# A change to a kernel

A Trainium2 kernel in raw Bass. Each change is traced through the code before it is run; then its result is given, and at the end why.

## The inputs

From the reference program:

~~~python
D_MODEL = 1024
BATCH = 1
SEQ = 256
DEPTH = 1
DEC_BATCH = 8
DEC_SEQ = 8
PAST_LEN = 2048
PAGE_SIZE = 128
MIX_WIDTH = D_MODEL
MOBA_HEADS = 8
MOBA_HEAD_DIM = 64
D_MOBA = MOBA_HEADS * MOBA_HEAD_DIM
MOBA_BLOCK = 256
MOBA_TOPK = 3
Q_BLOCK = 32
ROPE_THETA = 500000.0
ROPE_DIMS = MOBA_HEAD_DIM // 4
GLA_HEADS = 4
GLA_DK = 64
GLA_DV = 128
D_GLA_K = GLA_HEADS * GLA_DK
D_GLA = GLA_HEADS * GLA_DV
GLA_GATE_RANK = 16
GLA_GATE_NORM = 16.0
GLA_CHUNK = 64
D_FF = 2816
N_SUBLAYERS = 3
ALPHA = (2.0 * DEPTH) ** 0.25
BETA = (8.0 * DEPTH) ** -0.25
LN_EPS = 1e-5
RMS_EPS = 1e-6
MIX_COLS = (D_MOBA, D_MOBA, D_MOBA, D_GLA_K, D_GLA_K, D_GLA, D_GLA, GLA_GATE_RANK)
MIX_SPLITS = tuple(int(s) for s in np.cumsum(MIX_COLS)[:-1])
D_MIX_IN = int(sum(MIX_COLS))
kernel_name = 'hybrid_moba_gla_macaron_step'
_drawn_inputs = setup_inputs
def setup_inputs(seed: int = 0) -> dict:
    key = jax.random.key(seed)
    ks = jax.random.split(key, 21)
    n_pages = PAST_LEN // PAGE_SIZE
    n_phys = (DEC_BATCH * n_pages * 5) // 4
    def nrm(k, shape, scale):
        return jax.random.normal(k, shape, jnp.float32) * scale
    page_table = jax.random.permutation(ks[5], n_phys)[:DEC_BATCH * n_pages]
    page_table = page_table.reshape(DEC_BATCH, n_pages).astype(jnp.int32)
    return {
        'x_prompt': nrm(ks[0], (BATCH, SEQ, D_MODEL), 1.0),
        'x_sample': nrm(ks[1], (DEC_BATCH, DEC_SEQ, D_MODEL), 1.0),
        'cache_k': nrm(ks[2], (DEPTH, n_phys, PAGE_SIZE, MOBA_HEADS, MOBA_HEAD_DIM), 1.0),
        'cache_v': nrm(ks[3], (DEPTH, n_phys, PAGE_SIZE, MOBA_HEADS, MOBA_HEAD_DIM), 1.0),
        'state_gla': nrm(ks[4], (DEPTH, DEC_BATCH, GLA_HEADS, GLA_DK, GLA_DV), 1.0),
        'page_table': page_table,
        'c_prompt': nrm(ks[6], (BATCH, D_MODEL), 1.0),
        'c_sample': nrm(ks[7], (DEC_BATCH, D_MODEL), 1.0),
        'w_ada': nrm(ks[8], (DEPTH, D_MODEL, 3 * N_SUBLAYERS * D_MODEL), 0.5 * D_MODEL ** -0.5),
        'b_ada': nrm(ks[9], (DEPTH, 3 * N_SUBLAYERS * D_MODEL), 0.01),
        'ln_g': 1.0 + nrm(ks[10], (DEPTH, N_SUBLAYERS, D_MODEL), 0.01),
        'ln_b': nrm(ks[11], (DEPTH, N_SUBLAYERS, D_MODEL), 0.01),
        'w_ffn1_in': nrm(ks[12], (DEPTH, D_MODEL, 2 * D_FF), D_MODEL ** -0.5),
        'w_ffn1_out': nrm(ks[13], (DEPTH, D_FF, D_MODEL), BETA * D_FF ** -0.5),
        'w_mix_in': nrm(ks[14], (DEPTH, D_MODEL, D_MIX_IN), D_MODEL ** -0.5),
        'w_gk_up': nrm(ks[15], (DEPTH, GLA_GATE_RANK, D_GLA_K), GLA_GATE_RANK ** -0.5),
        'b_gk': nrm(ks[16], (DEPTH, D_GLA_K), 0.1),
        'gla_norm_g': 1.0 + nrm(ks[17], (DEPTH, GLA_DV), 0.01),
        'w_mix_out': nrm(ks[18], (DEPTH, MIX_WIDTH, D_MODEL), BETA * MIX_WIDTH ** -0.5),
        'w_ffn2_in': nrm(ks[19], (DEPTH, D_MODEL, 2 * D_FF), D_MODEL ** -0.5),
        'w_ffn2_out': nrm(ks[20], (DEPTH, D_FF, D_MODEL), BETA * D_FF ** -0.5),
    }
def setup_inputs(seed=0):
    import zlib
    import numpy as np
    out = dict(_drawn_inputs(seed))
    spreads = {}
    factors = {'ln_g': 3.106, 'gla_norm_g': 200.0, 'cache_v': 15.89, 'ln_b': 5.512, 'cache_k': 4.979}
    for name, (base, spread) in spreads.items():
        noise = np.random.default_rng([zlib.crc32(name.encode()), seed]).standard_normal(out[name].shape)
        drawn = base * np.exp(spread * noise) if base else spread * noise
        out[name] = __import__('jax').numpy.asarray(drawn.astype(out[name].dtype))
    for name, factor in factors.items():
        out[name] = (out[name] * factor).astype(out[name].dtype)
    return out
~~~

## The kernel

This version passes the check below. Parts that the changes do not touch are left out, as marked.

~~~python
from contextlib import ExitStack
import numpy as np
import concourse.bass as bass
from concourse import mybir
F32 = mybir.dt.float32
F32R = mybir.dt.float32r
I32 = mybir.dt.int32
ALU = mybir.AluOpType
ACT = mybir.ActivationFunctionType
X_AXIS = mybir.AxisListType.X
P = 128
D = 1024
KT = D // P
S = 256
NB, T = 8, 8
NS = NB * T
N = S + NS
TILES = [(0, P), (P, P), (S, NS)]
FF = 2816
FC = FF // P
H, HD = 8, 64
HP = H // 2
# ... lines 23 to 37 left out
STORED_MIX = 6
WORK = 9088
NPAIR = NB // 2
RING = 16
GROUPS = RING // 4
QR = H * T
CQ, CK, CV, CQG, CKG, CVG, CGG = 0, 4, 8, 12, 14, 16, 20
NCH = 24
SLOT = 2048
# ... lines 47 to 52 stand in the diff
        return 32
    return 32 * sum(1 for m in range(n % R, n + 1, R) if not MO <= m < MO + 2)
def is_ada(n):
    return n < F1 or (F1 <= n < O1 and (n - F1) % 2 == 1) or A2 <= n < MI
ADA_AT = {n: m for m, n in enumerate([n for n in range(END) if is_ada(n)])}
PAIR_AT = [0, 2, 1, 3] + list(range(4, 18))
WSLOTS = [n for n in range(END) if not is_ada(n)]
WPOS = {n: i for i, n in enumerate(WSLOTS)}
PARTS = [0 if is_ada(n) else 1 for n in range(END)]
def wbuf(n):
    return WPOS[n] % 2
# ... lines 64 to 69 left out
def mix_fills(k):
    fills = []
    if 3 <= k <= 6:
        fills += [("po", k - 3)]
# ... lines 74 to 94 left out
PAGE_GROUPS = [("k", 0, j, bi) for j in range(4) for bi in range(2)]
# ... lines 96 to 112 left out
for _i in range(NPAIR):
    _m = 5 * _i + 3
    if _i + 1 < NPAIR:
        PAGE_GROUPS += [("k", _i + 1, j, bi) for j in range(2) for bi in range(2)]
# ... lines 117 to 119 left out
    PAGE_GROUPS += [("v", _i, g, 0) for g in range(4)]
    if _i + 1 < NPAIR:
        PAGE_GROUPS += [("k", _i + 1, 2, bi) for bi in range(2)]
    PAGE_GROUPS += [("v", _i, g, 1) for g in range(4)]
    FILLS += [("p", _i, q) for q in range(5)]
    if _i + 1 < NPAIR:
        PAGE_GROUPS += [("k", _i + 1, 3, bi) for bi in range(2)]
# ... lines 127 to 130 left out
GROUP_AT = {key: n for n, key in enumerate(PAGE_GROUPS)}
# ... lines 132 to 135 left out
def place_groups():
    queue, last, buf, before = [(MI + x) % R for x in range(R)] + [IN_H], {}, [], []
    for n in range(len(PAGE_GROUPS)):
# ... lines 139 to 153 left out
        _, i, j, bi, p = key
# ... lines 155 to 168 left out
def shape_constants():
    p = np.arange(P)
    parts = {}
    parts["ident"] = np.eye(P)
    parts["comb"] = (np.arange(NC)[None] == p[:, None] % 32).astype(float)
    parts["mean"] = np.full((P, P), 1.0 / D)
    parts["gmean"] = np.full((P, P), 1.0 / GV)
    parts["eps"] = np.full((P, 1), LN_EPS)
# ... lines 177 to 183 left out
    parts["rot"] = rot
# ... lines 185 to 192 left out
    parts["cos"], parts["sin"] = cos, sin
# ... lines 194 to 196 left out
    parts["causal"] = np.concatenate([c1, c2], 1)
# ... lines 198 to 203 left out
    parts["own"] = own.reshape(P, -1)
    f = np.arange(4 * HD)[None]
    parts["diag"] = ((f // P == bi_[:, None]) & (f // HD % 2 == hh_[:, None])).astype(float)
    f = np.arange(HP * 2 * T)[None]
    parts["sel"] = ((f // 16 == c_[:, None]) & (f // 8 % 2 == bi_[:, None]) & (f % 8 == t_[:, None])).astype(float)
    tie = (np.arange(NBLK)[None, :] < np.arange(NBLK)[:, None]).astype(float)
    parts["tie"] = np.broadcast_to(tie.reshape(1, -1), (P, NBLK * NBLK))
    reset = np.ones((P, N))
    reset[:, [0] + [S + T * b for b in range(NB)]] = 0.0
    parts["reset"] = reset
# ... lines 214 to 217 left out
    parts["gmask"] = np.stack(masks, 1).reshape(P, -1).astype(float)
    parts["bmask"] = (np.arange(NB)[None] == q // T).astype(float)
    at, out = {}, []
    w = 0
    for name, a in parts.items():
# ... lines 223 to 226 left out
CAT, CTAB = shape_constants()
# ... lines 228 to 235 left out
def layer_kernel(nc, a, o):
    ctx = ExitStack()
    with ctx:
# ... lines 239 to 243 left out
        def C(name, rows=P):
            lo, hi = CAT[name]
            return cst[0:rows, lo:hi]
        with ExitStack() as weights:
            raw = sb("raw", [P, R, SLOT], F32, weights)
            wh = sb("wh", [P, 2, SLOT], F32R, weights)
            wl = sb("wl", [P, 2, SLOT], F32R, weights)
        ring = sb("ring", [P, RING, 512])
        kT = sb("kT", [P, 2, HP, 512])
        prob = sb("prob", [P, PAST])
        PT = sb("PT", [P, NPAGE, P])
        X = sb("X", [P, KT, N])
        Z = sb("Z", [P, KT, N])
# ... lines 257 to 259 left out
        Hh = sb("Hh", [P, KT, N], F32R)
        Hl = sb("Hl", [P, KT, N], F32R)
# ... lines 262 to 276 left out
        Qz = sb("Qz", [P, NB, HP, 32])
        knew = sb("knew", [P, HP, NS])
        vnew = sb("vnew", [P, H * HD])
        with ExitStack() as ffn:
            Gh = sb("Gh", [P, FC, N], F32R, ffn)
            Gl = sb("Gl", [P, FC, N], F32R, ffn)
        with ExitStack() as ends:
            sq = sb("sq", [P, 2, 2, N], F32, ends)
            xn = sb("xn", [P, 3, D], F32, ends)
            crow = sb("crow", [NC, D], F32, ends)
            csig = sb("csig", [NC, D], F32, ends)
            prow = sb("prow", [NPRM, P], F32, ends)
            scaled = sb("scaled", [P, KT, N], F32, ends)
        with ExitStack() as mixer:
            M = sb("M", [P, NCH, N], F32, mixer)
            W = sb("W", [P, WORK], F32, mixer)
# ... lines 293 to 300 stand in the diff
                return v.rearrange("p (k f) -> p k f", k=KT)
            if kind == "ffn_out":
                return v[:, 0:11 * P].rearrange("p (k f) -> p k f", k=11)
            raise ValueError(kind)
        def raw_view(n):
            if n == MO:
                return M[:, :, :].rearrange("p c n -> p (c n)")[:, 0:SLOT]
            return W[:, 0:SLOT] if n == MO + 1 else raw[:, n % R, :]
        def landing(n):
            return landed_mo[n - MO] if MO <= n < MO + 2 else landed[n % R]
        def page_at(b, j):
            if b == IN_H:
                half = (pages_h, pages_l)[j // 2][:, HP:KT, :].rearrange("p c n -> p (c n)")
# ... lines 314 to 358 left out
        used = sem("used")
# ... lines 360 to 365 left out
        out_read = sem("out_read")
# ... lines 367 to 379 left out
        go_sq, go_r, go_o, go_hi, go_done = sem("go_sq"), sem("go_r"), sem("go_o"), sem("go_hi"), sem("go_done")
# ... lines 381 to 401 left out
        class At:
            def __init__(self, n0=0, i=0, step=0):
                self.n0, self.i = n0 + i * step, None
            def __call__(self, f, off=0):
                return f(self.n0 + off)
# ... lines 407 to 410 left out
        def _(sp):
# ... lines 412 to 415 left out
            mix_out = a["w_mix_out"].rearrange("(k p) f -> p k f", p=P)
            def wait_used(n):
                kind, i, g, bi = PAGE_GROUPS[n]
# ... lines 419 to 422 left out
            def wait_free(t):
                n = t.n0
                if n == MO:
                    wait_used(LAST_GROUP[IN_M])
                elif n == MO + 1:
                    wait_used(LAST_GROUP[IN_W])
                elif MO + 2 <= n < F2 + 2:
                    wait_used(LAST_GROUP[n % R])
                elif n >= R and is_ada(n - R):
                    sp.wait_ge(used, n - R + 1)
                elif n >= R:
                    sp.wait_ge(lo_ready, t(split_through, -R))
            def load_wide(t, src, c):
                c = c if isinstance(c, int) else sp.snap(c)
                dst = raw_view(t.n0).rearrange("p (k f) -> p k f", k=KT)
                wait_free(t)
                for ks in (slice(0, 4), slice(4, 8)):
                    sp.dma_start(dst[:, ks, :], src[:, ks, bass.ds(c, 256)]).then_inc(landing(t.n0), 16)
            def load_ada(n):
                turn, half = divmod(ADA_AT[n], 2)
                pair = PAIR_AT[turn]
                dst = raw[:, n % R, :].rearrange("p (k f) -> p k f", k=4)
                wait_free(At(n))
                for x in range(2):
                    sp.dma_start(dst[:, 2 * x:2 * x + 2, :],
                                 ada[:, 4 * half + 2 * x:4 * half + 2 * x + 2, 512 * pair:512 * pair + 512]
                                 ).then_inc(landed[n % R], 16)
            def load_ffn_in(t, src, c):
                c = c if isinstance(c, int) else sp.snap(c)
                dst = raw[:, t.n0 % R, :].rearrange("p (a k f) -> p a k f", a=2, k=KT)
                wait_free(t)
                for h in range(2):
                    sp.dma_start(dst[:, h, :, :], src[:, :, h, bass.ds(c, P)]).then_inc(landed[t.n0 % R], 16)
            def load_ffn_out(t, src, half, c):
                c = c if isinstance(c, int) else sp.snap(c)
                dst = raw[:, t.n0 % R, 0:11 * P].rearrange("p (k f) -> p k f", k=11)
                wait_free(t)
                for lo, hi in ((0, 6), (6, 11)):
                    sp.dma_start(dst[:, lo:hi, :], src[:, 11 * half + lo:11 * half + hi, bass.ds(c, P)]
                                 ).then_inc(landed[t.n0 % R], 16)
            def load_pages(n):
                kind, i, g, bi = PAGE_GROUPS[n]
# ... lines 465 to 470 left out
                if GROUP_BEFORE[n] is not None:
                    wait_used(GROUP_BEFORE[n])
                elif b == IN_H:
                    sp.wait_ge(used, MI + 12)
                elif b == IN_M:
                    sp.wait_ge(tp_filled, FILL_AT[("po", 3)] + 1)
# ... lines 477 to 501 left out
                    sp.dma_start(wgk[:, :], a["w_gk_up"]).then_inc(s_gla, 16)
                    sp.dma_start(pages[:, :], a["page_table"]).then_inc(s_pg, 16)
            for i in range(4):
                for j in range(4):
                    load_ffn_out(At(O1 + j, i, 4), ffn_out[0], j % 2, i * 256 + P * (j // 2))
            for k in range(6):
                load_ada(A2 + k)
            for n in range(12):
# ... lines 510 to 517 stand in the diff
            for i in range(5):
                for j in range(4):
                    load_ffn_in(At(F2 + 2 + j, i, 4), ffn_in[1], i * 512 + P * (2 + j))
            for i in range(4):
                for j in range(4):
                    load_ffn_out(At(O2 + j, i, 4), ffn_out[1], j % 2, i * 256 + P * (j // 2))
            for n, (half, t) in enumerate(Y_GROUPS):
                t0, tn = TILES[t]
                if n in Y_ON_ACT:
# ... lines 527 to 529 left out
                fs = slice(512 * half, 512 * half + 512)
                dst = o["y_prompt"][t0:t0 + tn, fs] if t < 2 else o["y_sample"][:, fs]
                sp.dma_start(dst, xn[0:tn, t, fs]).then_inc(y_stored, 16)
# ... lines 533 to 535 left out
        def _(pe):
            ident = C("ident")
            def wait_high(t):
                pe.wait_ge(hi_ready, t(split_through))
            def wait_low(t):
                pe.wait_ge(lo_ready, t(split_through))
            def product(out, t, high, low, xh, xl, start, stop, low_waited):
# ... lines 543 to 548 left out
                for k, w in enumerate(low):
                    m = pe.matmul(out, w, xh[k], start=False, stop=stop and k == last)
                return m
            def first_slot(t, kind, b0, s):
                vh, vl = split_view(wh, t.n0, kind), split_view(wl, t.n0, kind)
# ... lines 554 to 556 left out
                for h in range(2):
                    for k in range(KT):
# ... lines 559 to 561 left out
                        pe.matmul(B[b0 + h][:, 0:N], part(vh, h, k), Hh[:, k, :], start=(k == 0), stop=False)
                        pe.matmul(B[b0 + h][:, 0:N], part(vh, h, k), Hl[:, k, :], start=False, stop=False)
                wait_low(t)
                for h in range(2):
                    for k in range(KT):
                        m = pe.matmul(B[b0 + h][:, 0:N], part(vl, h, k), Hh[:, k, :], start=False, stop=(k == KT - 1))
                m.then_inc(used, 1)
            def pair_slot(t, kind, b0):
                vh, vl = split_view(wh, t.n0, kind), split_view(wl, t.n0, kind)
                wait_high(t)
                xh, xl = [Hh[:, k, :] for k in range(KT)], [Hl[:, k, :] for k in range(KT)]
                for h in range(2):
                    if kind == "ffn_in":
                        high, low = [vh[:, h, k, :] for k in range(KT)], [vl[:, h, k, :] for k in range(KT)]
                    else:
# ... lines 577 to 582 stand in the diff
                wait_high(t)
                ks = range(11 * half, 11 * half + 11)
                product(B[bank][:, 0:N], t, [vh[:, k, :] for k in range(11)], [vl[:, k, :] for k in range(11)],
                        [Gh[:, k, :] for k in ks], [Gl[:, k, :] for k in ks],
                        half == 0, half == 1, False).then_inc(used, 1)
            def ada_slot(n):
                pair, half = divmod(ADA_AT[n], 2)
                v = raw[:, n % R, :].rearrange("p (k f) -> p k f", k=4)
# ... lines 591 to 596 left out
                m.then_inc(used, 1)
# ... lines 598 to 604 left out
            def hidden_out(base, read):
                for i in range(4):
                    for j in range(4):
                        if j % 2 == 0:
                            pe.wait_ge(out_read, i * 2 + (read + j // 2 - 1))
# ... lines 610 to 629 left out
            def x_tile(k):
                if k == 2:
                    pe.wait_ge(out_read, 1)
# ... lines 633 to 660 left out
            for i in range(11):
                for j in range(2):
                    pe.wait_ge(out_read, i * 2 + (READ["F1"] + j - 1))
                    if i == 0 and j == 0:
                        first_slot(At(F1), "ffn_in", 0, 0)
                    else:
                        pair_slot(At(F1 + 4 * i + 2 * j), "ffn_in", 2 * j)
# ... lines 668 to 672 left out
            hidden_out(O1, READ["O1"])
# ... lines 674 to 683 left out
            pe.wait_ge(out_read, READ["MI"])
            def turn_bank(key):
                n, m = FILL_AT[key], BEFORE[FILL_AT[key]]
                if m is not None:
# ... lines 688 to 694 left out
            def wait_dve(key):
                pe.wait_ge(tp_dve, dve_through(FILL_AT[key]))
# ... lines 697 to 700 left out
            def turn_keys(i, j, bi):
                at = wait_pages(("k", i, j, bi))
                for p in range(4):
                    bank = turn_bank(("k", i, j, bi, p))
                    for c in range(HP):
                        m = pe.transpose(bank[:, c * P:(c + 1) * P], at[p][:, c * P:(c + 1) * P], ident)
                    m.then_inc(tp_filled, 1)
            def scores(i, j):
                if 4 * i + j >= 2:
                    pe.wait_ge(s_act, 4 * i + j - 1)
                for bi in range(2):
                    wait_act(("k", i, j, bi, 3))
                    wait_dve(("k", i, j, bi, 3))
                    for c in range(HP):
# ... lines 715 to 717 left out
            def own_scores(i):
                bank = turn_bank(("own", i))
                for bi in range(2):
                    for c in range(HP):
# ... lines 722 to 724 left out
            def turn_probs(i):
                for q in range(5):
                    bank = turn_bank(("p", i, q))
                    pe.wait_ge(exp_done, 9 * i + min(2 * q + 2, 9))
                    if q < 4:
                        for p in range(4):
                            at = (4 * q + p) * P
                            m = pe.transpose(bank[:, p * P:(p + 1) * P], prob[:, at:at + P], ident)
# ... lines 733 to 741 stand in the diff
                            wait_act(("p", i, g))
                        else:
                            wait_dve(("p", i, g))
                    if i >= 1 and g == 0:
                        pe.wait_ge(om_ready, i)
                    for p in range(4):
                        for c in range(HP):
# ... lines 749 to 754 stand in the diff
                                  vnew[:, c * P:(c + 1) * P], start=False, stop=True)
                m.then_inc(pv_out, 1)
            def pick_heads(i):
                bank = turn_bank(("pick", i))
                pe.wait_ge(om_ready, i + 1)
                for bi in range(2):
                    m = pe.matmul(bank[:, 0:HP * 2 * T], om[:, bi * P:(bi + 1) * P], C("sel"), start=(bi == 0),
                                  stop=(bi == 1))
                m.then_inc(tp_filled, 1)
            def prompt_scores(h):
                bank = turn_bank(("ps", h))
                rows = slice(HD * (h % 2), HD * (h % 2) + HD)
# ... lines 767 to 775 left out
            def prompt_values(c):
                bank = turn_bank(("po", c))
                wait_act(("pt", 2 * c + 1))
                for hh in range(2):
                    o_ = bank[HD * hh:HD * hh + HD, :]
                    vs, pT = slice((2 * c + hh) * HD, (2 * c + hh + 1) * HD), ppT[hh]
# ... lines 782 to 785 left out
            def level(lv):
# ... lines 787 to 789 left out
                for t in tiles:
                    t0 = TILES[t][0]
                    i0 = t0 if lv < 5 else P
                    for h in range(GH):
                        rows = slice(GK * (h % 2), GK * (h % 2) + GK)
# ... lines 795 to 799 left out
                if lv == 0:
                    banks = [turn_bank(("ga2", odd)) for odd in range(2)]
                    for h in range(GH):
                        rows = slice(GK * (h % 2), GK * (h % 2) + GK)
# ... lines 804 to 807 left out
            def gla_out(h):
# ... lines 809 to 812 left out
                rows, c, vs = slice(GK * (h % 2), GK * (h % 2) + GK), h // 2, slice(h * GV, (h + 1) * GV)
# ... lines 814 to 817 left out
                for b in range(NB):
                    bs = slice(S + T * b, S + T * (b + 1))
# ... lines 820 to 837 left out
            def state_prompt():
                bank = turn_bank(("sp",))
                wait_act(("kd", 0))
                for c in range(GP):
                    cs = slice(c * 256, (c + 1) * 256)
# ... lines 843 to 846 left out
            def state_sample(b):
                bank = turn_bank(("ss", b))
                pe.wait_ge(km_ready, b + 1)
                for c in range(GP):
                    cs = slice(c * 256, (c + 1) * 256)
# ... lines 852 to 879 left out
            def gates():
# ... lines 881 to 883 left out
                for k in range(KT):
                    pe.matmul(rg[0:RANK, 0:N], wrgh[:, k, :], Hh[:, k, :], start=(k == 0), stop=False)
                    pe.matmul(rg[0:RANK, 0:N], wrgh[:, k, :], Hl[:, k, :], start=False, stop=False)
                    m = pe.matmul(rg[0:RANK, 0:N], wrgl[:, k, :], Hh[:, k, :], start=False, stop=(k == KT - 1))
# ... lines 888 to 894 left out
            def rotate(c):
                pe.wait_ge(out_read, READ["MI"] + c // 2 + 1)
# ... lines 897 to 904 left out
            def gap(n):
# ... lines 906 to 917 left out
                if n == 8:
                    pe.wait_ge(out_read, READ["MI"] + 8)
                    turn_back("nv", CV)
                if n == 10:
                    pe.wait_ge(out_read, READ["MI"] + 10)
                    turn_back("nvg", CVG)
            first_slot(At(MI), "wide", 0, 1)
            gap(0)
            for n in range(1, 12):
                pe.wait_ge(out_read, READ["MI"] + n - 1)
                pair_slot(At(MI + n), "wide", 2 * (n % 2))
                gap(n)
            pe.wait_ge(out_read, READ["MI"] + 12)
# ... lines 931 to 952 left out
            for i in range(NPAIR):
                m0 = 5 * i + 3
                if i + 1 < NPAIR:
# ... lines 956 to 965 left out
                    values(i, 0)
# ... lines 967 to 969 left out
                    values(i, 1)
                    scores(i + 1, 2)
                    own_scores(i + 1)
                    turn_keys(i + 1, 3, 0)
                    turn_keys(i + 1, 3, 1)
                    point(m0 + 4)
                    scores(i + 1, 3)
                    pick_heads(i)
                else:
                    point(m0)
# ... lines 980 to 993 stand in the diff
            pe.wait_ge(out_read, READ["F2"])
            first_slot(At(F2), "ffn_in", 0, 2)
            pair_slot(At(F2 + 1), "ffn_in", 2)
            for i in range(5):
                for j in range(4):
                    pe.wait_ge(out_read, i * 4 + (READ["F2"] + j + 1))
                    pair_slot(At(F2 + 2 + j, i, 4), "ffn_in", 2 * (j % 2))
            pe.wait_ge(g_ready, 2 * FC)
            hidden_out(O2, READ["O2"])
# ... lines 1003 to 1013 left out
        def _(act):
# ... lines 1015 to 1017 left out
            def high(t):
                n = t.n0
                act.wait_ge(landing(n), landed_need(n))
                if before_refill(n):
                    act.wait_ge(used, before_refill(n))
                act_(wh[:, wbuf(n), :], raw_view(n)).then_inc(hi_ready, 1)
            def round_input(s, lo=0, hi=KT):
                src = scaled if s else Z
                act.wait_ge(hs_ready, s + 1 + (1 if s or lo else 0))
                act_(Hh[:, lo:hi, S:N], src[:, lo:hi, S:N]).then_inc(hh_ready, 1)
                for k in range(lo, hi):
                    act.wait_ge(h_ready, KT * s + k + 1)
                    if s:
                        act_(Hh[:, k, 0:S], src[:, k, 0:S], ACT.Identity, bias=mod[:, 3 * s * KT + k, 0:1]
                             ).then_inc(hh_ready, 1)
                    else:
                        act_(Hh[:, k, 0:S], src[:, k, 0:S]).then_inc(hh_ready, 1)
# ... lines 1035 to 1051 left out
            def ada_rows(pair, last):
                act.wait_ge(used, last + 1)
# ... lines 1054 to 1069 left out
            for i in range(11):
                for j in range(2):
                    act.wait_ge(used, F1 + 4 * i + 2 * j + 1)
                    act.wait_ge(out_read, i * 2 + (READ["F1"] + j - 1))
# ... lines 1074 to 1091 left out
            def keys_act(i, j, bi):
                for p in range(4):
                    key = ("k", i, j, bi, p)
                    if on_act(key):
# ... lines 1096 to 1098 left out
                        else:
                            act.wait_ge(used, MI + 12)
                        act_(kT[:, bi, :, p * P:(p + 1) * P], tb(key).rearrange("p (c s) -> p c s", c=HP)
# ... lines 1102 to 1107 left out
            def exps(i, lo, hi):
                if lo == 0:
# ... lines 1110 to 1114 left out
                for n in range(lo, hi):
# ... lines 1116 to 1125 left out
            def out_high(i):
                wait_fill(("pick", i))
                act_(Hh[:, 0:HP, S + 2 * T * i:S + 2 * T * (i + 1)],
                     tb(("pick", i))[:, 0:HP * 2 * T].rearrange("p (c s) -> p c s", c=HP)).then_inc(o_hi, 1)
# ... lines 1130 to 1135 left out
            def prompt_high(c):
                wait_fill(("po", c))
                act_(Hh[:, c, 0:S], tb(("po", c))[:, 0:S]).then_inc(po_hi, 1)
            def prompt_turned(h):
                wait_fill(("pt", h))
                if h >= 2:
                    wait_fill(("po", h // 2 - 1))
# ... lines 1143 to 1151 left out
            def mix(k):
# ... lines 1153 to 1184 left out
                if k == 18:
                    act.wait_ge(go_o, 1)
                    act.wait_ge(v_used, v_index(2, 0, 3) + 1)
                    act_(Hh[:, HP:KT, :].rearrange("p c n -> p (c n)"), gtmp).then_inc(go_hi, 1)
            def turned_back(name, dst):
                for t, (_, tn) in enumerate(TILES):
# ... lines 1191 to 1193 left out
                    act_(dst[0:tn, t, :], tb((name, t))[0:tn, :]).then_inc(tp_act, 1)
            for n in range(12):
                act.wait_ge(used, MI + n + 1)
                c, b0 = 2 * MI_TILES[n], 2 * (n % 2)
                if n < 10:
                    act_(M[:, c, :], B[b0][:, 0:N]).then_inc(act_step, 1)
                    step.k += 1
                    act_(M[:, c + 1, :], B[b0 + 1][:, 0:N]).then_inc(out_read, 1)
# ... lines 1202 to 1214 left out
                if n == 4:
                    act.wait_ge(roped, 4)
                    act.wait_ge(q_zero, 1)
                    for hh in range(2):
                        for bi in range(2):
                            rows = slice(HD * hh, HD * hh + HD)
                            act_(Qz[rows, :, :, :].rearrange("p (i two) c s -> p two i c s", two=2
                                                             )[:, bi, :, :, 16 * bi + T * hh:16 * bi + T * hh + T],
                                 M[rows, CQ:CQ + HP, S:N].rearrange("p c (i two t) -> p two i c t", two=2, t=T)[:, bi]
                                 ).then_inc(q_ready, 1)
                if n == 5:
                    act.wait_ge(roped, 8)
                    act_(knew[:, :, :], M[:, CK:CK + HP, S:N]).then_inc(new_ready, 1)
# ... lines 1228 to 1260 left out
            for i in range(NPAIR):
                m0 = 5 * i + 3
                if i + 1 < NPAIR:
# ... lines 1264 to 1278 left out
                    scores_out(i + 1, 2)
                    keys_act(i + 1, 3, 0)
                    keys_act(i + 1, 3, 1)
                    point(m0 + 4)
                    scores_out(i + 1, 3)
                    out_high(i)
                else:
                    exps(i, 0, 9)
                    point(m0)
# ... lines 1288 to 1296 stand in the diff
            norm_root(1)
            round_input(2)
            for k in range(2):
                act.wait_ge(used, F2 + k + 1)
                act_(sg[:, k, :], B[2 * k][:, 0:N], ACT.Sigmoid).then_inc(sig_ready, 1)
                high(At(F2 + k + 2))
            for i in range(5):
                for j in range(4):
                    act.wait_ge(used, At(F2 + 2 + j, i, 4)(lambda m: m + 1))
                    act.wait_ge(out_read, i * 4 + (READ["F2"] + j + 1))
# ... lines 1307 to 1322 left out
                act.wait_ge(y_T, n + 1)
                act_(xn[0:tn, t, 512 * half:512 * (half + 1)], Y_BANKS[n][0:tn, :]).then_inc(y_act, 1)
        @block.vector
        def _(dve):
            step = Steps(dve, dve_step)
            def f32(v):
                return v.bitcast(F32)
            def low(t):
                n = t.n0
# ... lines 1332 to 1338 stand in the diff
                bias = prmT[:, lo:hi].unsqueeze(2).broadcast_to([P, hi - lo, NC])
                step(dve.tensor_tensor(mod[:, lo:hi, :], src, bias, ALU.add))
            def scale_vec(m):
                v = mod[:, m * KT:(m + 1) * KT, :]
                step(dve.tensor_scalar(v, v, 1.0, None, ALU.add))
            def gate_vec(m, w):
                v = mod[:, m * KT:(m + 1) * KT, :]
                step(dve.tensor_scalar(v, v, 1.0, w, ALU.add, ALU.mult))
            def samples(m):
                return mod[:, m * KT:(m + 1) * KT, 1:NC].unsqueeze(3).broadcast_to([P, KT, NB, T])
            def fuse_affine(s):
                sc, sh = mod[:, (3 * s + 1) * KT:(3 * s + 2) * KT, :], mod[:, 3 * s * KT:(3 * s + 1) * KT, :]
                lo = (s - 1) * KT
                g, b = [prmT[:, PRM_AT[name] + lo:PRM_AT[name] + lo + KT].unsqueeze(2).broadcast_to([P, KT, NC])
# ... lines 1353 to 1356 left out
            def modulate(s, lo=0, hi=KT):
                dst = scaled if s else Z
                ds = dst[:, lo:hi, S:N].rearrange("p k (b t) -> p k b t", b=NB)
                src = (Z if s else X)[:, lo:hi, S:N]
                if s:
                    r = rstd[:, S:N].unsqueeze(1).broadcast_to([P, KT, NS])
                    step(dve.tensor_tensor(dst[:, :, S:N], src, r, ALU.mult))
                    src = dst[:, :, S:N]
                step(dve.tensor_tensor(ds, src.rearrange("p k (b t) -> p k b t", b=NB), samples(3 * s + 1)[:, lo:hi],
                                       ALU.mult))
                dve.tensor_tensor(ds, ds, samples(3 * s)[:, lo:hi], ALU.add).then_inc(hs_ready, 1)
                def prompt(k):
                    sc = mod[:, (3 * s + 1) * KT + k, 0:1]
                    if s:
                        m = dve.scalar_tensor_tensor(out=dst[:, k, 0:S], in0=Z[:, k, 0:S], scalar=sc, in1=rstd[:, 0:S],
                                                     op0=ALU.mult, op1=ALU.mult)
                    else:
                        m = dve.tensor_scalar(dst[:, k, 0:S], X[:, k, 0:S], sc, mod[:, k, 0:1], ALU.mult, ALU.add)
                    m.then_inc(h_ready, 1)
                def rest(k):
                    dve.wait_ge(hh_ready, rounded(s, k))
                    hh = f32(Hh[:, k, 0:S])
                    if s:
                        m = dve.scalar_tensor_tensor(out=Hl[:, k, 0:S], in0=dst[:, k, 0:S],
                                                     scalar=mod[:, 3 * s * KT + k, 0:1], in1=hh, op0=ALU.add,
                                                     op1=ALU.subtract)
                    else:
                        m = dve.tensor_tensor(Hl[:, k, 0:S], dst[:, k, 0:S], hh, ALU.subtract)
                    m.then_inc(hl_ready, 1)
                prompt(lo)
                prompt(lo + 1)
                dve.wait_ge(hs_ready, s + 1 + (1 if s or lo else 0))
                dve.wait_ge(hh_ready, rounded(s, lo) - 1)
                dve.tensor_tensor(Hl[:, lo:hi, S:N], dst[:, lo:hi, S:N], f32(Hh[:, lo:hi, S:N]), ALU.subtract
                                  ).then_inc(hl_ready, 1)
                for k in range(lo, hi):
                    dve.wait_ge(h_ready, KT * s + k + 1)
                    rest(k)
                    if k + 2 < hi:
# ... lines 1396 to 1401 left out
            def residual(k, bank, g, last, done):
                one = lambda v: v.rearrange("p o n -> p (o n)")
                if isinstance(k, int):
                    zk, xk = Z[:, k, :], X[:, k, :]
                    gp, gs = mod[:, g * KT + k, 0:1], mod[:, g * KT + k, 1:NC]
                else:
                    zk, xk = one(Z[:, bass.ds(k, 1), :]), one(X[:, bass.ds(k, 1), :])
                    gp = one(mod[:, bass.ds(k + g * KT, 1), 0:1])
                    gs = one(mod[:, bass.ds(k + g * KT, 1), 1:NC])
                step(dve.tensor_scalar(zk[:, 0:S], bank[:, 0:S], gp, None, ALU.mult))
                m = dve.tensor_tensor(zk[:, S:N].rearrange("p (b t) -> p b t", b=NB),
                                      bank[:, S:N].rearrange("p (b t) -> p b t", b=NB),
                                      gs.unsqueeze(2).broadcast_to([P, NB, T]), ALU.mult)
                if last:
                    m.then_inc(out_read, 1)
                    dve.wait_ge(out_read, done)
                else:
                    step(m)
                dve.scalar_tensor_tensor(out=zk, in0=xk, scalar=ALPHA, in1=zk, op0=ALU.mult, op1=ALU.add
                                         ).then_inc(z_ready, 1)
            def norm(s, between=lambda: None):
                two = lambda v: v.unsqueeze(1).broadcast_to([P, 2, N])
                dve.wait_ge(mean_ready, s + 1)
                for j in range(4):
                    zj = Z[:, 2 * j:2 * j + 2, :]
                    dve.tensor_tensor(zj, zj, two(MEAN), ALU.subtract).then_inc(d_ready, 1)
# ... lines 1428 to 1431 left out
            def hidden(k, j, read):
                step(dve.tensor_tensor(hf[:, j, :], sg[:, j, :], B[2 * j][:, 0:N], ALU.mult))
                dve.tensor_tensor(hf[:, j, :], hf[:, j, :], B[2 * j + 1][:, 0:N], ALU.mult).then_inc(out_read, 1)
                dve.wait_ge(out_read, read)
                if isinstance(k, int):
                    gh, gl = Gh[:, k, :], Gl[:, k, :]
                else:
                    gh, gl = [v[:, bass.ds(k, 1), :].rearrange("p o n -> p (o n)") for v in (Gh, Gl)]
                step(dve.tensor_copy(gh, hf[:, j, :]))
                dve.tensor_tensor(gl, hf[:, j, :], f32(gh), ALU.subtract).then_inc(g_ready, 1)
# ... lines 1442 to 1444 left out
            dve.tensor_copy(prmT[:, :], B[1][:, 0:NPRM]).then_inc(out_read, 1)
            dve.wait_ge(out_read, 1)
            for lo, hi in ((0, KT // 2), (KT // 2, KT)):
                dve.wait_ge(ada_comb, 4 if lo else 2)
                add_bias(7 if lo else 6, NC * lo, lo, hi)
                add_bias(7 if lo else 6, NC * (KT + lo), KT + lo, KT + hi)
                scale = mod[:, KT + lo:KT + hi, :]
                step(dve.tensor_scalar(scale, scale, 1.0, None, ALU.add))
                dve.wait_ge(x_copied, hi)
                modulate(0, lo, hi)
            low(At(F1))
            low(At(F1 + 2))
            for i in range(11):
                for j in range(2):
                    dve.wait_ge(sig_ready, i * 2 + (j + 1))
                    hidden(i * 2 + j, j, i * 2 + (READ["F1"] + j + 1))
                    low(At(F1 + 2 * j + 4 if 2 * i + j < 20 else O1 + j, i if 2 * i + j < 20 else 0, 4))
# ... lines 1462 to 1469 left out
            dve.tensor_tensor(wrgl[:, :, :], wrg[:, :, :], f32(wrgh[:, :, :]), ALU.subtract).then_inc(rg_lo, 1)
            for i in range(4):
                for j in range(4):
                    if j % 2:
                        dve.wait_ge(used, At(O1 + j, i, 4)(lambda m: m + 1))
                        residual(i * 2 + j // 2, B[j // 2], 2, True, i * 2 + (READ["O1"] + j // 2 + 1))
                    if 4 * i + j < 14:
                        low(At(O1 + j + 2, i, 4))
            norm(0)
            modulate(1)
            low(At(MI))
            low(At(MI + 1))
# ... lines 1482 to 1491 left out
            def keys_dve(i, j, bi):
                for p in range(4):
                    key = ("k", i, j, bi, p)
                    if not on_act(key):
# ... lines 1496 to 1498 left out
                        dve.tensor_copy(kT[:, bi, :, p * P:(p + 1) * P], tb(key).rearrange("p (c s) -> p c s", c=HP)
# ... lines 1500 to 1506 left out
            def own(i):
                n = FILL_AT[("own", i)]
                wait_fill(("own", i))
                dst = prob_own[:, 0:NS]
                dve.tensor_tensor(dst, tb(("own", i))[:, 0:NS], own_mask[:, i, :], ALU.add).then_inc(tp_dve, 1)
                dve.wait_ge(tp_dve, dve_through(n))
                dve.tensor_reduce(bmax[:, NBLK:NBLK + 1], dst, X_AXIS, ALU.max).then_inc(own_ready, 1)
# ... lines 1514 to 1537 left out
            def probs_dve(i, q):
# ... lines 1539 to 1541 left out
                if q < 4:
                    dst, src = PT[:, 4 * q:4 * q + 4, :], tb(("p", i, q)).rearrange("p (k s) -> p k s", k=4)
                else:
                    dst, src = PT_own, tb(("p", i, q))[:, 0:P]
                dve.tensor_copy(dst, src).then_inc(tp_dve, 1)
# ... lines 1547 to 1553 left out
            def out_low(i):
                dve.wait_ge(o_hi, i + 1)
                ts = slice(S + 2 * T * i, S + 2 * T * (i + 1))
                dve.tensor_tensor(Hl[:, 0:HP, ts], tb(("pick", i))[:, 0:HP * 2 * T].rearrange("p (c s) -> p c s", c=HP),
                                  f32(Hh[:, 0:HP, ts]), ALU.subtract).then_inc(tp_dve, 1)
# ... lines 1559 to 1577 left out
            def prompt_low(c):
                dve.wait_ge(po_hi, c + 1)
                dve.tensor_tensor(Hl[:, c, 0:S], tb(("po", c))[:, 0:S], f32(Hh[:, c, 0:S]), ALU.subtract
                                  ).then_inc(tp_dve, 1)
            PS = GK ** -0.5
            def level_diff(lv):
# ... lines 1584 to 1591 left out
                m = dve.tensor_tensor(v[0], v[1], ref, ALU.subtract)
# ... lines 1593 to 1607 left out
            def level_masks(lv):
                mk = gmask[:, lv, :].unsqueeze(1).unsqueeze(1).broadcast_to([P, 2, GP, P])
                dst = att[:, 0:2, :, :]
                for odd in range(2):
# ... lines 1612 to 1614 left out
                    to = (masked if lv else dst).rearrange("p t (h two) i -> p two t h i", two=2)[:, odd]
# ... lines 1616 to 1626 left out
                else:
                    dve.tensor_tensor(dst, dst, masked, ALU.add).then_inc(att_ready, 1)
# ... lines 1629 to 1646 left out
            def state_new(b):
                wait_fill(("ss", b))
                src = tb(("ss", b)).rearrange("p (c h v) -> p c h v", c=GP, h=2)
                for h in range(2):
                    rows = slice(GK * h, GK * h + GK)
# ... lines 1652 to 1656 left out
            def mix(k):
# ... lines 1658 to 1665 left out
                if k == 12:
                    wait_fill(("po", 3))
# ... lines 1668 to 1670 left out
                    step(dve.tensor_tensor(tD[:, :, 0:S], bb[:, :, 0:S], bb[:, :, S - 1:S].broadcast_to([P, 2, S]),
                                           ALU.subtract))
                    bs = bb[:, :, S:N].rearrange("p c (b t) -> p c b t", b=NB)
                    dve.tensor_tensor(tD[:, :, S:N].rearrange("p c (b t) -> p c b t", b=NB), bs,
                                      bs[:, :, :, T - 1:T].broadcast_to([P, 2, NB, T]), ALU.subtract).then_inc(kd_diff, 1)
# ... lines 1676 to 1698 left out
                if k == 19:
                    dve.wait_ge(go_hi, 1)
                    dve.tensor_tensor(Hl[:, HP:KT, :].rearrange("p c n -> p (c n)"), gtmp,
                                      f32(Hh[:, HP:KT, :]).rearrange("p c n -> p (c n)"), ALU.subtract
                                      ).then_inc(go_done, 1)
# ... lines 1704 to 1719 left out
            def gates_out():
                dve.wait_ge(g_ln, 1)
                step(dve.tensor_scalar(tD[:, :, :], tD[:, :, :], 0.0, None, ALU.min))
                step(dve.tensor_tensor(tD[:, :, :], tD[:, :, :], tQ[:, :, :], ALU.subtract))
                for c in range(GP):
                    step(dve.tensor_tensor_scan(bb[:, c, :], C("reset"), tD[:, c, :], 0.0, ALU.mult, ALU.add))
            for n in range(12):
# ... lines 1727 to 1733 left out
                if n < 10:
                    low(At(MI + n + 2))
                else:
                    for h in range(2):
# ... lines 1738 to 1740 left out
                        if h:
                            m.then_inc(out_read, 1)
                            dve.wait_ge(out_read, READ["MI"] + n + 1)
# ... lines 1744 to 1751 left out
                if n == 5:
                    dve.wait_ge(out_read, READ["MI"] + 6)
# ... lines 1754 to 1775 left out
            for i in range(NPAIR):
# ... lines 1777 to 1800 left out
                    own(i + 1)
                    own_heads(i)
                    keys_dve(i + 1, 3, 0)
                    keys_dve(i + 1, 3, 1)
                    point(m0 + 4)
                else:
                    point(m0)
                    probs_dve(i, 0)
                    probs_dve(i, 1)
# ... lines 1810 to 1824 stand in the diff
            modulate(2)
            for k in range(2):
                dve.wait_ge(sig_ready, FC + k + 1)
                hidden(k, k, READ["F2"] + k + 1)
                low(At(F2 + k + 2))
            for i in range(5):
                for j in range(4):
                    dve.wait_ge(sig_ready, i * 4 + (FC + 3 + j))
                    hidden(i * 4 + (2 + j), j % 2, i * 4 + (READ["F2"] + 3 + j))
                    low(At(F2 + 4 + j, i, 4))
                    if i < 2:
                        stream(1, 4 * i + j)
            for i in range(3):
                for j in range(4):
                    if j % 2:
                        dve.wait_ge(used, At(O2 + j, i, 4)(lambda m: m + 1))
                        residual(i * 2 + j // 2, B[j // 2], 8, True, i * 2 + (READ["O2"] + j // 2 + 1))
                    low(At(O2 + j + 2, i, 4))
            low(At(O2 + 14))
            dve.wait_ge(used, O2 + 14)
            residual(6, B[0], 8, True, READ["O2"] + 7)
            low(At(O2 + 15))
            dve.wait_ge(used, O2 + 16)
            residual(7, B[1], 8, True, READ["O2"] + 8)
# ... lines 1849 to 1931 left out
~~~

## The check

Each version is built for the chip and then run in the instruction-level simulator with its race detector on. The run must end, and the outputs must be finite and agree with the reference within bounds. A version can fail by a data race, a semaphore race, a deadlock, NaN or inf, wrong values, a read of memory that it has not written, or a refusal by the build. The simulator fills memory that was never written with NaN and refuses most reads of bytes that still belong to an earlier tile. The race detector takes semaphore waits and drains, with what follows from them, as order. Queue order serves between TensorE's matmuls and transposes, except in the row-tile case below; on another engine it does not order a compute instruction's write after an earlier compute instruction's read, whatever the distance. It also counts as data races, when nothing orders them, two engines on one PSUM bank and 32-partition quadrant, reads included; two matmuls from different row tiles of one tiling mode into one bank and quadrant; and two Pool instructions in which different Q7 cores both read or both write the same 16 partitions, the cores being counted from each operand's start partition. A wait on an engine's compute instruction covers its earlier compute instructions. Most reads of SBUF or PSUM bytes last written under another tensor's name are refused, padding included.

## Change 1, to the kernel above

~~~diff
--- before.py
+++ after.py
@@ -47,6 +47,7 @@
 R = 4
 A1, F1, O1, A2, MI, MO, F2, O2, END = 0, 8, 52, 68, 74, 86, 90, 112, 128
 MI_TILES = [0, 1, 2, 3, 6, 7, 4, 5, 8, 9, 10, 11]
+MO_BANKS = [0, 3, 5, 0]
 READ = {"F1": 1, "O1": 23, "MI": 31, "MO": 43, "F2": 47, "O2": 69}
 def landed_need(n):
     if MO <= n < MO + 2:
@@ -293,8 +294,11 @@
             small = sb("small", [P, 192], F32, mixer)
         B = [ctx.enter_context(nc.psum_tensor(f"B{i}", [P, 512], F32)) for i in range(8)]
         OB = 2
+        low_mo = Gh[:, :, :].rearrange("p c n -> p (c n)")[:, SLOT:2 * SLOT]
         def split_view(t, n, kind):
             v = t[:, wbuf(n), :]
+            if n == MO + 1 and t is wl:
+                v = low_mo
             if kind == "ffn_in":
                 return v.rearrange("p (a k f) -> p a k f", a=2, k=KT)
             if kind == "wide":
@@ -510,8 +514,11 @@
                 load_wide(At(MI + n), mix_in, 256 * MI_TILES[n])
             sp.wait_ge(s_pg, 16)
             for n in range(len(PAGE_GROUPS)):
+                for k in range(2):
+                    if n == len(PAGE_GROUPS) - 6 + 2 * k:
+                        load_wide(At(MO + k), mix_out, 256 * k)
                 load_pages(n)
-            for k in range(4):
+            for k in range(2, 4):
                 load_wide(At(MO + k), mix_out, 256 * k)
             for k in range(2):
                 load_ffn_in(At(F2 + k), ffn_in[1], P * k)
@@ -577,6 +584,31 @@
                         fs = slice(h * P, (h + 1) * P)
                         high, low = [vh[:, k, fs] for k in range(KT)], [vl[:, k, fs] for k in range(KT)]
                     m = product(B[b0 + h][:, 0:N], t, high, low, xh, xl, True, True, h == 1)
+                m.then_inc(used, 1)
+            def early_slot(k):
+                t = At(MO + k)
+                vh, vl = split_view(wh, t.n0, "wide"), split_view(wl, t.n0, "wide")
+                parts = [(c, 0, N) for c in range(HP, KT)] + [(c, 0, S) for c in range(HP)]
+                wait_high(t)
+                for h in range(2):
+                    for c, lo, hi in parts:
+                        out, w = B[MO_BANKS[k] + h][:, lo:hi], vh[:, c, h * P:(h + 1) * P]
+                        pe.matmul(out, w, Hh[:, c, lo:hi], start=(c == HP), stop=False)
+                        pe.matmul(out, w, Hl[:, c, lo:hi], start=False, stop=False)
+                wait_low(t)
+                for h in range(2):
+                    for c, lo, hi in parts:
+                        pe.matmul(B[MO_BANKS[k] + h][:, lo:hi], vl[:, c, h * P:(h + 1) * P], Hh[:, c, lo:hi],
+                                  start=False, stop=False)
+            def late_slot(k):
+                t = At(MO + k)
+                vh, vl = split_view(wh, t.n0, "wide"), split_view(wl, t.n0, "wide")
+                for h in range(2):
+                    out, fs = B[MO_BANKS[k] + h][:, S:N], slice(h * P, (h + 1) * P)
+                    for c in range(HP):
+                        pe.matmul(out, vh[:, c, fs], Hh[:, c, S:N], start=False, stop=False)
+                        pe.matmul(out, vh[:, c, fs], Hl[:, c, S:N], start=False, stop=False)
+                        m = pe.matmul(out, vl[:, c, fs], Hh[:, c, S:N], start=False, stop=(c == HP - 1))
                 m.then_inc(used, 1)
             def hidden_slot(t, half, bank):
                 vh, vl = split_view(wh, t.n0, "ffn_out"), split_view(wl, t.n0, "ffn_out")
@@ -733,9 +765,9 @@
                     else:
                         m = pe.transpose(bank[:, 0:P], prob_own, ident)
                     m.then_inc(tp_filled, 1)
-            def values(i, bi):
+            def values(i, bi, lo=0, hi=4):
                 out = B[OB][:, bi * P:(bi + 1) * P]
-                for g in range(4):
+                for g in range(lo, hi):
                     at = wait_pages(("v", i, g, bi))
                     if bi == 0:
                         if on_act(("p", i, g)):
@@ -749,6 +781,8 @@
                             m = pe.matmul(out[32 * c:32 * c + 32, :], PT[:, 4 * g + p, 32 * c:32 * c + 32],
                                           at[p][:, c * P:(c + 1) * P], start=(g == 0 and p == 0), stop=False)
                     m.then_inc(v_used, 1)
+                if hi < 4:
+                    return
                 wait_dve(("p", i, 4))
                 for c in range(HP):
                     m = pe.matmul(out[32 * c:32 * c + 32, :], PT_own[:, 32 * c:32 * c + 32],
@@ -980,14 +1014,19 @@
                     turn_probs(i)
                     point(m0 + 1)
                     values(i, 0)
-                    values(i, 1)
+                    pe.wait_ge(go_done, 1)
+                    wait_dve(("po", HP - 1))
+                    early_slot(0)
+                    values(i, 1, 0, 2)
+                    early_slot(1)
+                    values(i, 1, 2, 4)
                     pick_heads(i)
-            pe.wait_ge(go_done, 1)
             wait_dve(("pick", NPAIR - 1))
-            for k in range(4):
-                if k >= 2:
-                    pe.wait_ge(out_read, READ["MO"] + k - 1)
-                pair_slot(At(MO + k), "wide", 2 * (k % 2))
+            late_slot(0)
+            late_slot(1)
+            pair_slot(At(MO + 2), "wide", MO_BANKS[2])
+            pe.wait_ge(out_read, READ["MO"] + 1)
+            pair_slot(At(MO + 3), "wide", MO_BANKS[3])
             norm_mean(1)
             norm_var(1)
             keep_busy(B[2], 12)
@@ -1288,9 +1327,9 @@
                     probs_act(i)
                     point(m0 + 1)
                     act.wait_ge(s_out, 8 * NPAIR)
-                    out_high(i)
                     high(At(MO))
                     high(At(MO + 1))
+                    out_high(i)
             for k in range(4):
                 high(At(MO + k + 2))
             norm_squares(1)
@@ -1332,7 +1371,8 @@
                 dve.wait_ge(hi_ready, t(split_through))
                 if before_refill(n):
                     dve.wait_ge(used, before_refill(n))
-                dve.tensor_tensor(wl[:, wbuf(n), :], raw_view(n), f32(wh[:, wbuf(n), :]), ALU.subtract
+                dst = low_mo if n == MO + 1 else wl[:, wbuf(n), :]
+                dve.tensor_tensor(dst, raw_view(n), f32(wh[:, wbuf(n), :]), ALU.subtract
                                   ).then_inc(lo_ready, 1)
             def add_bias(bank, col, lo, hi):
                 src = B[bank][:, col:col + NC * (hi - lo)].rearrange("p (m c) -> p m c", c=NC)
@@ -1810,15 +1850,15 @@
                     totals(i)
                     probs_dve(i, 4)
                     point(m0 + 1)
+                    low(At(MO))
+                    low(At(MO + 1))
                     own_heads(i)
                     out_low(i)
-                    low(At(MO))
-                    low(At(MO + 1))
             dve.wait_ge(stored, STORED_MIX * 16)
             for k in range(4):
                 dve.wait_ge(used, MO + k + 1)
-                residual(2 * k, B[2 * (k % 2)], 5, False, None)
-                residual(2 * k + 1, B[2 * (k % 2) + 1], 5, True, READ["MO"] + k + 1)
+                residual(2 * k, B[MO_BANKS[k]], 5, False, None)
+                residual(2 * k + 1, B[MO_BANKS[k] + 1], 5, True, READ["MO"] + k + 1)
                 if k < 3:
                     low(At(MO + k + 2))
             norm(1, lambda: low(At(F2 + 1)))
~~~

### Trace

1. Hunks in order.
   - `MO_BANKS = [0, 3, 5, 0]`: slot pairs B0/B1, B3/B4, B5/B6, B0/B1.
   - `low_mo`: flat columns 2048:4096 of `Gh`. `split_view` returns it for the low half of MO+1.
   - SP: MO and MO+1 loads move inside the page loop, before the sixth-last and fourth-last groups.
   - PE: `early_slot`, `late_slot`; `values` takes `lo, hi`; new tail order.
   - ACT: both `high` calls precede `out_high(3)`.
   - DVE: `low` picks `low_mo` for MO+1; both `low` calls precede `own_heads(3)`; residuals read `MO_BANKS`.

2. Why does MO+1's low half need a new home? The `weights` stack holds raw (32 KiB a partition), wh (16 KiB) and wl (16 KiB), then closes. ring (16·512·4 = 32 KiB), kT (2·4·512·4 = 16 KiB), prob (8 KiB) and PT (16·128·4 = 8 KiB) then follow. So kT lies on wh, prob on wl[0], PT on wl[1]. `wbuf`: the non-ada slots before MO number 22+16+12 = 50, so MO uses buffer 0 and MO+1 buffer 1. `values(3, 1)` still reads PT, so a low half in wl[1] would overwrite it; `low_mo` avoids that.

3. Is wh free when `high(At(MO))` writes over kT? `act.wait_ge(s_out, 8 * NPAIR)` = 32 stands before it. Four score rounds of two sequences make 8 per pair, so PE has finished with kT. s_out's increment line is hidden, but the count fits PE's `scores`, not the moved `own_heads`.

4. Is wl[0] free of prob for `low(At(MO))`? DVE has run `probs_dve(3, 4)`, whose source is filled by the last transpose of `turn_probs(3)`. That fill covers PE's earlier reads of prob, and `exp_done` precedes them. DVE's own reads of scores precede the exps in that chain. The body of `totals` is hidden.

5. What lies under `low_mo`? M shares its base with Gh. Floats 2048:4096 are M chunks 6.4 to 12.8: part of CK, CV, and the start of CQG. DVE writes them after `point(m0)`, point 18, where mix 19 posts go_done. Prompt attention is behind `wait_fill(("po", 3))`. Pages of IN_M were used before SP loaded MO, and DVE follows that through hi_ready. MO's weights occupy M[0:2048], disjoint from it. Both writer and reader use the name Gh, 2048 floats, viewed as k=8, f=256.
   F2 later rewrites Gh only after DVE waited for `used` at MO+2 and beyond, and late_slot(1) increments `used` after its last low_mo read.

6. Buffer reuse afterwards. MO+2 takes wh[0] and wl[0] after the previous user, MO, which increments `used` in `late_slot(0)` after its last read. MO+3 takes wh[1] and wl[1] after late_slot(1), which follows all PT reads on PE. Exactly one increment each: `early_slot` has none.

7. Arithmetic. Early high pass: chunks 4..7 over 0:320 and chunks 0..3 over 0:256, with Hh and Hl. Early low pass: the same ranges with Hh. Late: chunks 0..3 over 256:320, all three terms. Each product appears once.
   `start=(c == HP)` is true only for the first Hh matmul of each bank, over 0:N, so bits are cleared once and set for all 320 columns. Late matmuls add. No matmul with stop set writes columns 0:256; for the chip, the Trainium skill's PSUM page says last_mm behaves as 0x0.

8. Does splitting `values` disturb B2? Call (0,2) does g=0,1 with the start at g=0, p=0, then returns. Call (2,4) has no start and then adds the own part. early_slot(0) comes before this group and early_slot(1) writes B3/B4, so its start clears other banks only.

9. Operand readiness in early_slot(0). `go_done` covers Hh and Hl chunks 4..7; `wait_dve(("po", 3))` covers chunks 0..3, columns 0:256. ACT's `out_high(3)` and DVE's `out_low(3)` write columns S+48:S+64, which early parts do not read for chunks below HP. late_slot follows `wait_dve(("pick", 3))`.

10. Free banks. B0/B1 and B3/B4: `values(3, 0)` waits for p,3,0..3 and, at its end, p,3,4; go_done covers the GLA readers. turn_probs waited for all exps, hence for the scores' reads. Could `pick_heads(3)` land in B3 or B4, now open? The bank table is left out; this cannot be settled. B5/B6 for MO+2 follow the pick wait. MO+3 reuses B0/B1 after READ["MO"]+1, which covers both k=0 residuals. norm_mean's bank is hidden too.

11. Deadlock? PAGE_GROUPS: 8 + 3·16 + 8 = 64. MO loads before group 58, MO+1 before 60; groups 56..59 are v,3,g,0 and 60..63 are v,3,g,1. `wait_used(LAST_GROUP[IN_M])` needs an index below 58, and IN_W's below 60, or SP waits for a group it has yet to load. `place_groups` is mostly left out, so its last assignments are unseen. A plain six-buffer rotation would violate this, but whether the tail retires M and W is not printed.

12. Other cycles: PE after values(3,0) waits for go_done; DVE and ACT reach mix 19 without needing values(3,1). ACT then does high(MO) and high(MO+1), DVE both lows, PE early slots, values, pv_out, then own_heads, pick, out_high, out_low. Had `own_heads` stayed ahead of low(MO+1), this would lock; the reorder closes it. SP needs no v,3,g,1 group used before loading MO+1, provided step 11 holds.

13. Weighing: the printed lines close aliasing, bits, sums and the engine cycle. Unseen remain LAST_GROUP for M and W, pick's bank and the mean bank. The riskiest new access is DVE's write of `low_mo` over M, closed by hi_ready behind the IN_M and IN_W waits. The forecast is a pass, with a deadlock over LAST_GROUP as the main alternative.

Verdict before the run: it passes the check (chance of passing: 66 in 100).

### Result

The version passed the check. It also gave the right result on a Trainium2 chip.

## Why change 1 passed

A near version read memory that it had not written, or went out of bounds:

~~~text
RuntimeError: Attempt to read data for sbuf tensor PT (id: 13) accessed memory that's potentially conflicting with
  - wl (line 241, 
~~~

From that version to this one:

~~~diff
--- before.py
+++ after.py
@@ -295,6 +295,9 @@
         B = [ctx.enter_context(nc.psum_tensor(f"B{i}", [P, 512], F32)) for i in range(8)]
         OB = 2
+        low_mo = Gh[:, :, :].rearrange("p c n -> p (c n)")[:, SLOT:2 * SLOT]
         def split_view(t, n, kind):
             v = t[:, wbuf(n), :]
+            if n == MO + 1 and t is wl:
+                v = low_mo
             if kind == "ffn_in":
                 return v.rearrange("p (a k f) -> p a k f", a=2, k=KT)
@@ -1369,5 +1372,6 @@
                 if before_refill(n):
                     dve.wait_ge(used, before_refill(n))
-                dve.tensor_tensor(wl[:, wbuf(n), :], raw_view(n), f32(wh[:, wbuf(n), :]), ALU.subtract
+                dst = low_mo if n == MO + 1 else wl[:, wbuf(n), :]
+                dve.tensor_tensor(dst, raw_view(n), f32(wh[:, wbuf(n), :]), ALU.subtract
                                   ).then_inc(lo_ready, 1)
             def add_bias(bank, col, lo, hi):
~~~

The easiest break is the low half of MO+1. `wbuf(MO + 1)` is 1 (position 51 of the non-ada slots). The name `wl` holds two 8 KiB buffers; in the printed allocation order, `prob` lies on the first and `PT` on the second.

The new tail runs `early_slot(1)`, with its `wait_low`, before `values(i, 1, 2, 4)`. That call still multiplies from `PT[:, 4 * g + p, ...]` and then `PT_own`. DVE must therefore produce this low half while `PT` is live.

The line `dst = low_mo if n == MO + 1 else wl[:, wbuf(n), :]` sends it into `Gh`, and `split_view` gives PE the same view. Those bytes overlay M floats 2048 to 4095. MO's raw weights use M floats 0 to 2047, and DVE writes only after `point(m0 + 1)` and `hi_ready`.

The near version differs only in these lines and wrote `wl[:, 1, :]`. Its run refused a read of `PT` because the bytes conflict with `wl`. The message names the two tensors but no instruction; the read is likely one in the `values(3, 1)` calls. The deciding rule is the checker's: most reads of SBUF or PSUM bytes last written under another tensor's name are refused. Here the overwrite would also have replaced live probabilities.

MO's own low half may use `wl[0]`, since `turn_probs(3)` has already read `prob`.

The trace in hindsight. Step 2 decided it: it placed `PT` on wl[1] and saw that `values(3, 1)` still reads it, which fits the near version's message: it names `PT` and `wl`, though not the instruction. Step 5 closed the new location. The recounts hold: position 50 for MO, 6.4 to 12.8 chunks of M, 64 page groups, s_out 32. Steps 3, 4, 10, 11 and 12 rested partly on left-out lines: the s_out increments, `totals`, the bank table, `place_groups` and `own_heads`. The pass settles for the checker that the early MO and MO+1 loads do not wait on unloaded groups, and that neither the pick bank nor the mean bank collides. The chip run gave the right result as well.

To carry over. When weight preparation is moved ahead of the last reads of an attention phase, map each destination buffer by byte offset to the tensors that share it, and check that none is still to be read; if one is, confirm that writer and reader both use the new place.
